# A change to a kernel

A Trainium2 kernel in Tile. Each change is traced through the code before it is run; then its result is given, and at the end why.

## The inputs

From the reference program:

~~~python
D_MODEL = 1024
BATCH = 1
SEQ = 512
DEPTH = 2
N_META = 16
S5_GROUP = 16
S5_GROUPS = D_MODEL // S5_GROUP
S5_STATE = 64
N_HEADS = 16
HEAD_DIM = D_MODEL // N_HEADS
D_FF = ((8 * D_MODEL + 3 * 256 - 1) // (3 * 256)) * 256
Q_BLOCK = 128
N_A_LAYERS = DEPTH // 2
N_B_LAYERS = DEPTH - N_A_LAYERS
RMS_EPS = 1e-6
DT_MIN = 1e-3
DT_MAX = 1e-1
kernel_name = "s5_yoco_stickbreaking_hybrid"
_drawn_inputs = setup_inputs
def setup_inputs(seed: int = 0) -> dict:
    key = jax.random.key(seed)
    ks = jax.random.split(key, 24)
    f32 = jnp.float32
    G, P, C = S5_GROUPS, S5_STATE, S5_GROUP
    HD = N_HEADS * HEAD_DIM
    x = jax.random.normal(ks[0], (BATCH, SEQ, D_MODEL), f32)
    meta_tokens = jax.random.normal(ks[1], (N_META, D_MODEL), f32)
    norm_mix = 1.0 + 0.02 * jax.random.normal(ks[2], (DEPTH, D_MODEL), f32)
    norm_ffn = 1.0 + 0.02 * jax.random.normal(ks[3], (DEPTH, D_MODEL), f32)
    n_idx = jnp.arange(P, dtype=f32)
    s5_a_re = -0.5 + 0.01 * jax.random.normal(ks[4], (N_A_LAYERS, G, P), f32)
    s5_a_im = math.pi * n_idx + 0.01 * jax.random.normal(ks[5], (N_A_LAYERS, G, P), f32)
    s5_log_dt = jax.random.uniform(ks[6], (N_A_LAYERS, G), f32, math.log(DT_MIN), math.log(DT_MAX))
    s5_b_re = jax.random.normal(ks[7], (N_A_LAYERS, G, P, C), f32) * (2 * C) ** -0.5
    s5_b_im = jax.random.normal(ks[8], (N_A_LAYERS, G, P, C), f32) * (2 * C) ** -0.5
    s5_c_re = jax.random.normal(ks[9], (N_A_LAYERS, G, C, P), f32) * P ** -0.5
    s5_c_im = jax.random.normal(ks[10], (N_A_LAYERS, G, C, P), f32) * P ** -0.5
    s5_d = jax.random.normal(ks[11], (N_A_LAYERS, D_MODEL), f32)
    s5_w_glu = jax.random.normal(ks[12], (N_A_LAYERS, D_MODEL, 2 * D_MODEL), f32) * D_MODEL ** -0.5
    norm_kv = 1.0 + 0.02 * jax.random.normal(ks[13], (D_MODEL,), f32)
    w_kv = jax.random.normal(ks[14], (D_MODEL, 2 * HD), f32) * D_MODEL ** -0.5
    w_q = jax.random.normal(ks[15], (N_B_LAYERS, D_MODEL, HD), f32) * D_MODEL ** -0.5
    w_o = jax.random.normal(ks[16], (N_B_LAYERS, HD, D_MODEL), f32) * HD ** -0.5
    w_ffn_in = jax.random.normal(ks[17], (DEPTH, D_MODEL, 2 * D_FF), f32) * D_MODEL ** -0.5
    w_ffn_out = jax.random.normal(ks[18], (DEPTH, D_FF, D_MODEL), f32) * D_FF ** -0.5
    norm_final = 1.0 + 0.02 * jax.random.normal(ks[19], (D_MODEL,), f32)
    return {"x": x, "meta_tokens": meta_tokens, "norm_mix": norm_mix, "norm_ffn": norm_ffn,
            "s5_a_re": s5_a_re, "s5_a_im": s5_a_im, "s5_log_dt": s5_log_dt,
            "s5_b_re": s5_b_re, "s5_b_im": s5_b_im, "s5_c_re": s5_c_re, "s5_c_im": s5_c_im,
            "s5_d": s5_d, "s5_w_glu": s5_w_glu, "norm_kv": norm_kv, "w_kv": w_kv,
            "w_q": w_q, "w_o": w_o, "w_ffn_in": w_ffn_in, "w_ffn_out": w_ffn_out,
            "norm_final": norm_final}
def setup_inputs(seed=0):
    import zlib
    import numpy as np
    out = dict(_drawn_inputs(seed))
    spreads = {}
    factors = {'norm_mix': 5.137,
     'norm_ffn': 2.989,
     's5_a_re': 8.0,
     'norm_kv': 4.878,
     'norm_final': 2.846}
    for name, (base, spread) in spreads.items():
        noise = np.random.default_rng([zlib.crc32(name.encode()), seed]).standard_normal(out[name].shape)
        drawn = base * np.exp(spread * noise) if base else spread * noise
        out[name] = __import__('jax').numpy.asarray(drawn.astype(out[name].dtype))
    for name, factor in factors.items():
        out[name] = (out[name] * factor).astype(out[name].dtype)
    return out
~~~

## The kernel

This version passes the check below. Parts that the changes do not touch are left out, as marked.

~~~python
import math
from contextlib import ExitStack
import numpy as np
import concourse.bass as bass
import concourse.tile as tile
from concourse import mybir
from concourse._compat import with_exitstack
F32 = mybir.dt.float32
F32R = mybir.dt.float32r
BF16 = mybir.dt.bfloat16
I32 = mybir.dt.int32
ACTF = mybir.ActivationFunctionType
ALU = mybir.AluOpType
PSUM = bass.MemoryType.PSUM
DRAM = bass.MemoryType.DRAM
D = 1024
KD = D // 128
NTOK = 528
NREAL = 512
T = 8
NCH = NTOK // T
NG = 64
NPAIR = NG // 2
NST = 64
CH = 16
NH = 16
AHEAD = 2
PADW = (T - 1) * CH
N1F = 8
N1K = 4
HD = 64
DFF = 2816
KF = DFF // 128
EPS = 1e-6
MAGIC = 12582912.0
G_MIX0, G_FFN0, G_KV, G_MIX1, G_FFN1, G_FIN, G_D = range(7)
OFF = {0: 0, 1: 128, 2: 256, 3: 384}
@with_exitstack
def trunk_kernel(ctx, tc, xu, xn, prm, octp, gvec, c_id, c_rev, c_i16, c_blk, c_mask,
                 w_glu, w_in0, w_out0, w_kv, w_q, w_o, w_in1, w_out1, out):
    nc = tc.nc
    pe, dve, act, pool, sp = nc.tensor, nc.vector, nc.scalar, nc.gpsimd, nc.sync
    base = ctx.enter_context(tc.tile_pool(name="base", bufs=1))
    raw_p = ctx.enter_context(tc.tile_pool(name="wraw", bufs=3))
    wh_p = ctx.enter_context(tc.tile_pool(name="wh", bufs=3))
    wl_p = ctx.enter_context(tc.tile_pool(name="wl", bufs=3))
    rs_p = ctx.enter_context(tc.tile_pool(name="rs", bufs=1))
    x_p = ctx.enter_context(tc.tile_pool(name="xs", bufs=1))
    dram = ctx.enter_context(tc.tile_pool(name="dram", bufs=1, space=DRAM))
    h = [base.tile([128, NTOK], F32, tag=f"h{k}", name=f"h{k}") for k in range(KD)]
    gv = base.tile([128, 7, KD], F32, tag="gv", name="gv")
    ident = base.tile([128, 128], F32, tag="ident", name="ident")
    ones = base.tile([128, 128], F32, tag="ones", name="ones")
    epsc = base.tile([128, 1], F32, tag="epsc", name="epsc")
    steps = []
    def add_w(src, n, kt):
        for f in range(n):
            k0 = 0
            while k0 < kt:
                nk = min(8, kt - k0)
                steps.append((src, f, k0, nk))
                k0 += nk
# ... lines 63 to 77 left out
    def w_load(n):
        while state["load"] <= min(n, len(steps) - 1):
            i = state["load"]
            src, f, k0, nk = steps[i]
            r = raw_p.tile([128, 8, 128], F32, tag="raw", name=f"raw{i}")
            sp.dma_start(out=r[:, 0:nk, :], in_=src[f, :, k0 * 128:(k0 + nk) * 128].rearrange("p (k m) -> p k m", m=128))
            raws[i] = r
            state["load"] += 1
    def w_split(n):
        while state["split"] <= min(n, len(steps) - 1):
            i = state["split"]
            w_load(i + 2)
            src, f, k0, nk = steps[i]
            r = raws.pop(i)[:, 0:nk, :]
            wh = wh_p.tile([128, 8, 128], F32R, tag="wh", name=f"wh{i}")
            wl = wl_p.tile([128, 8, 128], F32R, tag="wl", name=f"wl{i}")
            act.activation(out=wh[:, 0:nk, :], in_=r, func=ACTF.Copy)
            dve.tensor_tensor(out=wl[:, 0:nk, :], in0=r, in1=wh[:, 0:nk, :], op=ALU.subtract)
            splits[i] = (wh, wl)
            state["split"] += 1
    def w_next():
        i = state["use"]
        w_split(i + AHEAD)
        state["use"] += 1
        return splits.pop(i), steps[i][3], steps[i][2]
    def mm_steps(ps, xh, xl, cols, first=True, last=True):
        (wh, wl), nk, k0 = w_next()
        for k in range(nk):
            kk = k0 + k
            for j, (w, x) in enumerate(((wh, xh), (wh, xl), (wl, xh))):
                for (pc, c0, n) in cols:
                    pe.matmul(ps[pc][:, 0:n], lhsT=w[:, k, :], rhs=x[kk][:, c0:c0 + n],
                              start=(first and k == 0 and j == 0), stop=(last and k == nk - 1 and j == 2))
            yield
    def mm_tile(ps, xh, xl, cols, first=True, last=True):
        for _ in mm_steps([ps[:, 0], ps[:, 1]], xh, xl, cols, first, last):
            pass
    COLS_A = [(0, 0, 264), (1, 264, 264)]
    def x_tiles(tag, n):
        a = [x_p.tile([128, n], F32R, tag=f"{tag}h{k}", name=f"{tag}h{k}") for k in range(KD)]
        b = [x_p.tile([128, n], F32R, tag=f"{tag}l{k}", name=f"{tag}l{k}") for k in range(KD)]
        return a, b
    def split_x(k, xh, xl, n, gain):
        if gain is None:
            act.activation(out=xh[k], in_=h[k][:, 0:n], func=ACTF.Copy)
            dve.tensor_tensor(out=xl[k], in0=h[k][:, 0:n], in1=xh[k], op=ALU.subtract)
        else:
            g = gv[:, gain, k:k + 1]
            act.activation(out=xh[k], in_=h[k][:, 0:n], func=ACTF.Copy, scale=g)
            dve.scalar_tensor_tensor(out=xl[k], in0=h[k][:, 0:n], scalar=g, in1=xh[k], op0=ALU.mult, op1=ALU.subtract)
    def ssq_add(k, ssq, n, eng=None):
        e = eng or pool
        if k == 0:
            e.tensor_tensor(out=ssq, in0=h[k][:, 0:n], in1=h[k][:, 0:n], op=ALU.mult)
        else:
            sq = rs_p.tile([128, NTOK], F32, tag="sq", name="sq")
            e.tensor_tensor(out=sq[:, 0:n], in0=h[k][:, 0:n], in1=h[k][:, 0:n], op=ALU.mult)
            e.tensor_tensor(out=ssq, in0=ssq, in1=sq[:, 0:n], op=ALU.add)
    def new_ssq(n):
        t = rs_p.tile([128, NTOK], F32, tag="ssq", name="ssq")
        return t[:, 0:n]
    def make_rstd(ps, ssq, n, tmp):
        m = n // 2
        r = rs_p.tile([128, NTOK], F32, tag="rstd", name="rstd")
        v, t = tmp
        for j in range(2):
            pe.matmul(ps[j][:, 0:m], lhsT=ones, rhs=ssq[:, j * m:(j + 1) * m], start=True, stop=True)
        for j in range(2):
            dve.tensor_scalar(out=v[:, j * m:(j + 1) * m], in0=ps[j][:, 0:m], scalar1=1.0 / D, scalar2=EPS, op0=ALU.mult, op1=ALU.add)
# ... lines 147 to 153 left out
        dve.tensor_tensor(out=rn, in0=rn, in1=t, op=ALU.mult)
        return r
    sp.dma_start(out=gv, in_=gvec)
    dve.memset(ones, 1.0)
    dve.memset(epsc, EPS)
    act.preload_act_table_set("trig_and_small")
    with ExitStack() as s5x:
        s5 = s5x.enter_context(tc.tile_pool(name="s5", bufs=1))
        psum = s5x.enter_context(tc.tile_pool(name="psA", bufs=3, space=PSUM))
        pstg = s5x.enter_context(tc.tile_pool(name="psS", bufs=1, space=PSUM))
        def bank2(name):
            return psum.tile([128, 2, 512], F32, tag="b2", name=name)
        def bank1(name):
            return pstg.tile([128, 512], F32, tag=name, name=name)
        ct = s5.tile([128, NPAIR, NCH], F32, tag="ct", name="ct")
        st = s5.tile([128, NPAIR, NCH], F32, tag="st", name="st")
        pr = s5.tile([128, 2, T + 1, NPAIR], F32, tag="pr", name="pr")
        y1 = s5.tile([128, T + 1, NPAIR, 2], F32, tag="y1", name="y1")
        y2 = s5.tile([128, T + 1, NPAIR, 2], F32, tag="y2", name="y2")
        m8 = s5.tile([128, NPAIR], F32, tag="m8", name="m8")
        rsu = s5.tile([128, NCH], F32, tag="rsu", name="rsu")
        dg = s5.tile([128, KD], F32, tag="dg", name="dg")
        i16 = s5.tile([128, CH], F32, tag="i16", name="i16")
        phc = [s5.tile([128, NCH, 8], I32, tag=f"part{j}", name=f"phc{j}") for j in range(4)]
        pha = s5.tile([128, NCH, 8], F32, tag="part4", name="pha")
        hpi = s5.tile([128, 1], F32, tag="hpi", name="hpi")
        rev = s5.tile([NCH, NCH], F32, tag="rev", name="rev")
        io1 = s5x.enter_context(tc.tile_pool(name="io1", bufs=1))
        io2 = s5x.enter_context(tc.tile_pool(name="io2", bufs=2))
        opd, uu, ett_, oo, stg, vps, ysbs, decs, es = {}, {}, {}, {}, {}, {}, {}, {}, {}
        def loads(o):
            p = io2.tile([128, 704], F32, tag="op", name="op")
            sp.dma_start(out=p, in_=octp[o])
            opd[o], uu[o] = p, h[o].rearrange("p (g c) -> p g c", g=8)
        def pb(o, comp):
            return pr[:, comp, 1:T, 4 * o:4 * o + 4].rearrange("p s a -> p a s").unsqueeze(3).to_broadcast([128, 4, T - 1, CH])
        def e_stage(o):
            p = opd[o]
            sb_, sc_ = bank1("sb"), bank1("sc")
            b_ = sb_[:, 0:128].rearrange("p (e q c) -> p e q c", e=2, q=4)
            dve.tensor_tensor(out=b_, in0=p[:, 0:128].rearrange("p (e q c) -> p e q c", e=2, q=4),
                              in1=p[:, 128:192].rearrange("p (q c) -> p q c", q=4).unsqueeze(1).to_broadcast([128, 2, 4, CH]), op=ALU.mult)
            act.activation(out=sc_[:, 0:256], in_=p[:, 192:448], func=ACTF.Copy)
            stg[o] = sc_
            et = io1.tile([128, 2, 4, T, CH], F32, tag="e", name="e")
            es[o] = et
            n = T - 1
            def vb(e):
                return b_[:, e].unsqueeze(2).to_broadcast([128, 4, n, CH])
            ta = io1.tile([128, 4, n, CH], F32, tag="ta", name="ta")
            tb = io1.tile([128, 4, n, CH], F32, tag="tb", name="tb")
            dve.tensor_tensor(out=et[:, 0, :, 1:], in0=vb(0), in1=pb(o, 0), op=ALU.mult)
            yield
            dve.tensor_tensor(out=ta, in0=vb(1), in1=pb(o, 1), op=ALU.mult)
            pool.tensor_tensor(out=et[:, 0, :, 1:], in0=et[:, 0, :, 1:], in1=ta, op=ALU.subtract)
            yield
            dve.tensor_tensor(out=et[:, 1, :, 1:], in0=vb(0), in1=pb(o, 1), op=ALU.mult)
            yield
            dve.tensor_tensor(out=tb, in0=vb(1), in1=pb(o, 0), op=ALU.mult)
            pool.tensor_tensor(out=et[:, 1, :, 1:], in0=et[:, 1, :, 1:], in1=tb, op=ALU.add)
            act.activation(out=et[:, :, :, 0, :], in_=b_, func=ACTF.Copy)
            yield
        def e_trans(o):
            et = es.pop(o)
            ep = bank2("ep")
            for e in range(2):
                for q in range(4):
                    pe.transpose(ep[:, e, 128 * q:128 * q + 128], et[:, e, q].rearrange("p s c -> p (s c)"), ident)
            ett = io1.tile([128, 2, 4, 128], F32, tag="et", name="et")
            for e in range(2):
                act.activation(out=ett[:, e], in_=ep[:, e].rearrange("p (q m) -> p q m", q=4), func=ACTF.Copy)
            ett_[o] = ett
        def v_mm(o):
            ett, u = ett_.pop(o), uu[o]
            vp = bank2("vp")
            for e in range(2):
                for g in range(8):
                    q, g2 = divmod(g, 2)
                    pe.matmul(vp[64 * g2:64 * g2 + 64, e, q * NCH:(q + 1) * NCH], lhsT=ett[:, e, q, 64 * g2:64 * g2 + 64],
                              rhs=u[:, g, :], start=True, stop=True)
            vps[o] = vp
        def u_stage(o):
            pool.tensor_tensor(out=uu[o], in0=uu[o], in1=rsu.unsqueeze(1).to_broadcast([128, 8, NCH]), op=ALU.mult)
            dec = io2.tile([128, 4, NCH], F32, tag="dec", name="dec")
            act.activation(out=dec, in_=m8[:, 4 * o:4 * o + 4].unsqueeze(2).to_broadcast([128, 4, NCH]), func=ACTF.Copy)
            pool.memset(dec[:, :, 0:1], 0.0)
            decs[o] = dec
        def drain(g):
            for _ in g:
                pass
        with tc.tile_pool(name="init", bufs=1) as ini:
            def sm(tag, shape=(128, NPAIR), dt=F32):
                return ini.tile(list(shape), dt, tag=tag, name=tag)
            pm = sm("pm", (128, 3, NPAIR))
            act.dma_start(out=pm, in_=prm)
            blk = sm("blk", (128, 128))
            act.dma_start(out=blk, in_=c_blk)
            for j in range(KD):
                sp.dma_start(out=h[j], in_=xu[:, 8 * j:8 * j + 8, :].rearrange("p g c -> p (g c)"))
                if j == 3:
                    loads(0)
            act.dma_start(out=ident, in_=c_id)
            act.dma_start(out=rev, in_=c_rev)
            act.dma_start(out=i16, in_=c_i16)
            rps = bank1("sb")
            sqs = []
            def square(j):
                sq = ini.tile([128, 8, NCH], F32, tag=f"sq{j}", name="sq")
                act.activation(out=sq, in_=h[j].rearrange("p (g c) -> p g c", g=8), func=ACTF.Square)
                sqs.append(sq)
            def fold(j):
                sr = ini.tile([128, NCH], F32, tag=f"sr{j}", name="sr")
                dve.tensor_reduce(out=sr, in_=sqs[j].rearrange("p g c -> p c g"), axis=mybir.AxisListType.X, op=ALU.add)
                pe.matmul(rps[:, 0:NCH], lhsT=blk, rhs=sr, start=(j == 0), stop=(j == KD - 1))
            are, aim, ldt = pm[:, 0, :], pm[:, 1, :], pm[:, 2, :]
            def exp_poly(dst, x, tg):
                t = sm(f"{tg}t")
                n = sm(f"{tg}n")
                p = sm(f"{tg}p")
                dve.tensor_scalar(out=x, in0=x, scalar1=-87.0, scalar2=88.0, op0=ALU.max, op1=ALU.min)
                dve.tensor_scalar(out=t, in0=x, scalar1=1.4426950408889634, scalar2=MAGIC + 127.0, op0=ALU.mult, op1=ALU.add)
                dve.tensor_scalar(out=n, in0=t, scalar1=MAGIC + 127.0, scalar2=None, op0=ALU.subtract)
                dve.scalar_tensor_tensor(out=x, in0=n, scalar=-0.693359375, in1=x, op0=ALU.mult, op1=ALU.add)
                dve.scalar_tensor_tensor(out=x, in0=n, scalar=2.12194440e-4, in1=x, op0=ALU.mult, op1=ALU.add)
                dve.tensor_scalar(out=t.bitcast(I32), in0=t.bitcast(I32), scalar1=23, scalar2=None, op0=ALU.logical_shift_left)
                dve.tensor_scalar(out=p, in0=x, scalar1=1.0 / 5040, scalar2=None, op0=ALU.mult)
                for c in (1.0 / 720, 1.0 / 120, 1.0 / 24, 1.0 / 6, 0.5, 1.0):
                    dve.scalar_tensor_tensor(out=p, in0=p, scalar=c, in1=x, op0=ALU.add, op1=ALU.mult)
                dve.scalar_tensor_tensor(out=dst, in0=p, scalar=1.0, in1=t, op0=ALU.add, op1=ALU.mult)
            dt = sm("dt")
            ang = sm("ang")
            kq = sm("kq")
            ph = sm("ph", (128, T + 1, NPAIR), I32)
            mg = sm("mg", (128, T + 1, NPAIR))
            xa = sm("xa")
            pool.memset(ph[:, 0, :], 0)
            for j in range(4):
# ... lines 291 to 296 left out
            dve.tensor_scalar(out=kq, in0=ang, scalar1=0.15915494309189535, scalar2=MAGIC, op0=ALU.mult, op1=ALU.add)
            dve.tensor_scalar(out=kq, in0=kq, scalar1=MAGIC, scalar2=None, op0=ALU.subtract)
            for c in (-6.28125, -0.0019350051879882812, -3.0199159819e-07):
                dve.scalar_tensor_tensor(out=ang, in0=kq, scalar=c, in1=ang, op0=ALU.mult, op1=ALU.add)
            dve.tensor_scalar(out=ang, in0=ang, scalar1=4294967296.0 / (2 * math.pi), scalar2=2147483520.0, op0=ALU.mult, op1=ALU.min)
            dve.tensor_scalar(out=ph[:, 1, :], in0=ang, scalar1=-2147483520.0, scalar2=None, op0=ALU.max)
            sc = float(np.nextafter(np.float32(2 * math.pi / 4294967296.0), np.float32(0)))
            cs = sm("cs", (128, T + 1, NPAIR))
            sn = sm("sn", (128, T + 1, NPAIR))
            def sincos():
                act.activation(out=sn, in_=ph, func=ACTF.Sin, scale=sc)
                act.activation(out=cs, in_=ph, func=ACTF.Abs)
                act.activation(out=cs, in_=cs, func=ACTF.Sin, scale=-sc, bias=hpi)
            def int_powers(p, cnt):
                w = p.shape[2]
                n = 2
                while n < cnt:
                    m = min(n, cnt - n)
                    pool.tensor_tensor(out=p[:, n, :], in0=p[:, n // 2, :], in1=p[:, n // 2, :], op=ALU.add)
                    if m > 1:
                        pool.tensor_tensor(out=p[:, n + 1:n + m, :], in0=p[:, 1:m, :],
                                           in1=p[:, n:n + 1, :].to_broadcast([128, m - 1, w]), op=ALU.add)
                    n += m
            for j in range(KD):
                square(j)
            int_powers(ph, T + 1)
            for j in range(4):
                pool.tensor_copy(phc[j][:, 1, :], ph[:, T, 8 * j:8 * j + 8])
                int_powers(phc[j], NCH)
            exp_poly(mg[:, 1, :], xa, "eb")
            sincos()
            n = 2
            while n <= T:
                m = n // 2
                dve.tensor_tensor(out=mg[:, m + 1:n + 1, :], in0=mg[:, 1:m + 1, :],
                                  in1=mg[:, m:m + 1, :].to_broadcast([128, m, NPAIR]), op=ALU.mult)
                n *= 2
            den = sm("den")
            t0 = sm("t0")
            fr = sm("fr")
            fi = sm("fi")
            am1 = sm("am1")
            dve.tensor_tensor(out=den, in0=are, in1=are, op=ALU.mult)
            dve.tensor_tensor(out=t0, in0=aim, in1=aim, op=ALU.mult)
            dve.tensor_tensor(out=den, in0=den, in1=t0, op=ALU.add)
            dve.reciprocal(out=den, in_=den)
            dve.tensor_tensor(out=pr[:, 0], in0=mg, in1=cs, op=ALU.mult)
            dve.tensor_tensor(out=pr[:, 1], in0=mg, in1=sn, op=ALU.mult)
            dve.tensor_copy(m8, mg[:, T, :])
            def tables(j):
                a = slice(8 * j, 8 * j + 8)
                act.activation(out=pha, in_=phc[j], func=ACTF.Abs)
                act.activation(out=ct[:, a], in_=pha.rearrange("p c a -> p a c"), func=ACTF.Sin, scale=-sc, bias=hpi)
                act.activation(out=st[:, a], in_=phc[j].rearrange("p c a -> p a c"), func=ACTF.Sin, scale=sc)
            def tables(j):
                a = slice(8 * j, 8 * j + 8)
                act.activation(out=pha, in_=phc[j], func=ACTF.Abs)
                act.activation(out=ct[:, a], in_=pha.rearrange("p c a -> p a c"), func=ACTF.Sin, scale=-sc, bias=hpi)
                act.activation(out=st[:, a], in_=phc[j].rearrange("p c a -> p a c"), func=ACTF.Sin, scale=sc)
            def rs_chain():
                for j in range(KD):
                    fold(j)
                    yield
                vv = sm("vv", (128, NCH))
                tt = sm("tt", (128, NCH))
                dve.tensor_scalar(out=vv, in0=rps[:, 0:NCH], scalar1=1.0 / D, scalar2=EPS, op0=ALU.mult, op1=ALU.add)
                yield
                dve.tensor_scalar(out=tt.bitcast(I32), in0=vv.bitcast(I32), scalar1=1, scalar2=None, op0=ALU.logical_shift_right)
                yield
                dve.tensor_scalar(out=rsu.bitcast(I32), in0=tt.bitcast(I32), scalar1=-1.0, scalar2=float(0x5F3759DF), op0=ALU.mult, op1=ALU.add)
                yield
                for _ in range(3):
                    dve.tensor_tensor(out=tt, in0=rsu, in1=rsu, op=ALU.mult)
                    yield
                    dve.scalar_tensor_tensor(out=tt, in0=tt, scalar=-0.5, in1=vv, op0=ALU.mult, op1=ALU.mult)
                    yield
                    dve.scalar_tensor_tensor(out=rsu, in0=tt, scalar=1.5, in1=rsu, op0=ALU.add, op1=ALU.mult)
                    yield
            def f_chain():
                dve.tensor_scalar(out=am1, in0=pr[:, 0, 1, :], scalar1=1.0, scalar2=None, op0=ALU.subtract)
                a_i = pr[:, 1, 1, :]
                yield
                dve.tensor_tensor(out=fr, in0=am1, in1=are, op=ALU.mult)
                dve.tensor_tensor(out=t0, in0=a_i, in1=aim, op=ALU.mult)
                yield
                dve.tensor_tensor(out=fr, in0=fr, in1=t0, op=ALU.add)
                dve.tensor_tensor(out=fi, in0=a_i, in1=are, op=ALU.mult)
                yield
                dve.tensor_tensor(out=fr, in0=fr, in1=den, op=ALU.mult)
                dve.tensor_tensor(out=t0, in0=am1, in1=aim, op=ALU.mult)
                yield
                dve.tensor_tensor(out=fi, in0=fi, in1=t0, op=ALU.subtract)
                yield
                dve.tensor_tensor(out=fi, in0=fi, in1=den, op=ALU.mult)
                yield
            def weave(*gens):
                gens = list(gens)
                while gens:
                    gens = [g for g in gens if next(g, 0) is None]
            weave(e_stage(0), rs_chain(), f_chain())
            e_trans(0)
            def fb(x):
                return x.unsqueeze(1).to_broadcast([128, T + 1, NPAIR])
            qr = sm("qr", (128, T + 1, NPAIR))
            qi = sm("qi", (128, T + 1, NPAIR))
            qt = sm("qt", (128, T + 1, NPAIR))
            dve.tensor_tensor(out=qr, in0=pr[:, 0], in1=fb(fr), op=ALU.mult)
            dve.tensor_tensor(out=qt, in0=pr[:, 1], in1=fb(fi), op=ALU.mult)
            dve.tensor_tensor(out=qr, in0=qr, in1=qt, op=ALU.subtract)
            dve.tensor_tensor(out=qi, in0=pr[:, 0], in1=fb(fi), op=ALU.mult)
            dve.tensor_tensor(out=qt, in0=pr[:, 1], in1=fb(fr), op=ALU.mult)
            dve.tensor_tensor(out=qi, in0=qi, in1=qt, op=ALU.add)
            for c0, c1 in ((0, 4), (4, NPAIR)):
                if c0:
                    tables(0)
                for g2 in range(2):
                    a = slice(64 * g2, 64 * g2 + 64)
                    act.activation(out=y1[0:64, :, c0:c1, g2], in_=qr[a, :, c0:c1], func=ACTF.Copy)
                    act.activation(out=y1[64:128, :, c0:c1, g2], in_=qi[a, :, c0:c1], func=ACTF.Copy, scale=-1.0)
                    act.activation(out=y2[0:64, :, c0:c1, g2], in_=qi[a, :, c0:c1], func=ACTF.Copy, scale=-1.0)
                    act.activation(out=y2[64:128, :, c0:c1, g2], in_=qr[a, :, c0:c1], func=ACTF.Copy, scale=-1.0)
            u_stage(0)
            v_mm(0)
            dve.tensor_tensor(out=dg, in0=gv[:, G_D, :], in1=gv[:, G_MIX0, :], op=ALU.mult)
        oc = s5x.enter_context(tc.tile_pool(name="oct", bufs=1))
        oc2 = s5x.enter_context(tc.tile_pool(name="oct2", bufs=2))
        oc3 = s5x.enter_context(tc.tile_pool(name="oct3", bufs=3))
        mtile = [oc.tile([128, 8, 128], F32, tag=f"m{i}", name=f"m{i}") for i in range(2)]
        stile = [oc.tile([128, 4, 2, NCH + 1], F32, tag=f"s{i}", name=f"s{i}") for i in range(2)]
        zpad = oc.tile([128, PADW], F32, tag="zpad", name="zpad")
        pool.memset(zpad, 0.0)
        rdt = [dram.tile([CH, 8, PADW + T * CH], F32, tag=f"rd{i}", name=f"rd{i}") for i in range(2)]
        for i in range(2):
            sp.dma_start(out=rdt[i][:, :, 0:PADW].rearrange("c g k -> g c k"), in_=zpad)
            pool.memset(stile[i][:, :, :, 0:1], 0.0)
        zh, zl = x_tiles("x", NTOK)
        def o_stage(o):
            c_ = stg.pop(o)
            n = T + 1
            def xb(i):
                return c_[:, 128 * i:128 + 128 * i].rearrange("p (g c) -> p g c", g=8).unsqueeze(2).to_broadcast([128, 8, n, CH])
            def yb(y):
                return y[:, :, 4 * o:4 * o + 4, :].rearrange("p s q e -> p (q e) s").unsqueeze(3).to_broadcast([128, 8, n, CH])
            ot = oc3.tile([128, 8, n, CH], F32, tag="ot", name="ot")
            to = oc.tile([128, 8, n, CH], F32, tag="to", name="to")
# ... lines 442 to 445 left out
        def r_mm(o):
            ot, p = oo[o], opd.pop(o)
            bb = p[:, 448:704].rearrange("p (g c) -> p g c", g=8)
            rp = bank2("rp")[:, 0]
            for q in range(4):
                for g2 in range(2):
                    pe.matmul(rp[32 * q:32 * q + 32, 0:128], lhsT=bb[:, 2 * q + g2, :],
                              rhs=ot[:, 2 * q + g2, 0:T, :].rearrange("p s c -> p (s c)"), start=(g2 == 0), stop=(g2 == 1))
            rsb = oc.tile([128, T * CH], F32, tag="rsb", name="rsb")
            act.activation(out=rsb, in_=rp[:, 0:128], func=ACTF.Copy, scale=gv[:, G_MIX0, o:o + 1])
            return rsb
        def m_dma(o, rsb):
            dve.scalar_tensor_tensor(out=rsb[:, 0:CH], in0=i16, scalar=dg[:, o:o + 1], in1=rsb[:, 0:CH], op0=ALU.mult, op1=ALU.add)
            rd = rdt[o % 2]
            sp.dma_start(out=rd[:, :, PADW:].rearrange("c g k -> g c k"), in_=rsb)
            src = bass.AP(rd.tensor, rd.offset, [[CH, T], [8 * (PADW + T * CH), CH], [PADW + T * CH, 8], [1, T * CH]])
            sp.dma_start(out=mtile[o % 2], in_=src)
        def rot(o):
            vp = vps.pop(o)
            v = vp[:, :, 0:4 * NCH].rearrange("p e (q c) -> p e q c", q=4)
            cb = ct[:, 4 * o:4 * o + 4, :].unsqueeze(1).to_broadcast([128, 2, 4, NCH])
            sb = st[:, 4 * o:4 * o + 4, :].unsqueeze(1).to_broadcast([128, 2, 4, NCH])
            dec = decs.pop(o)
            def t4(tag):
                return oc.tile([128, 2, 4, NCH], F32, tag=tag, name=tag)
            t1, t2 = t4("t1"), t4("t2")
            dve.tensor_tensor(out=t1, in0=v, in1=cb, op=ALU.mult)
            dve.tensor_tensor(out=t2, in0=v, in1=sb, op=ALU.mult)
            yield
            dve.tensor_tensor(out=t1[:, 0], in0=t1[:, 0], in1=t2[:, 1], op=ALU.add)
            dve.tensor_tensor(out=t1[:, 1], in0=t1[:, 1], in1=t2[:, 0], op=ALU.subtract)
            yield
            w = t4("w")
            for e in range(2):
                dve.tensor_tensor_scan(out=w[:, e].rearrange("p a c -> p (a c)"), data0=dec.rearrange("p a c -> p (a c)"),
                                       data1=t1[:, e].rearrange("p a c -> p (a c)"), initial=0.0, op0=ALU.mult, op1=ALU.add)
            yield
            t1, t2 = t4("t1"), t4("t2")
            dve.tensor_tensor(out=t1, in0=w, in1=cb, op=ALU.mult)
            dve.tensor_tensor(out=t2, in0=w, in1=sb, op=ALU.mult)
            yield
            s = stile[o % 2]
            for g2 in range(2):
                a = slice(64 * g2, 64 * g2 + 64)
                dve.tensor_tensor(out=s[0:64, :, g2, 1:], in0=t1[a, 0], in1=t2[a, 1], op=ALU.subtract)
                dve.tensor_tensor(out=s[64:128, :, g2, 1:], in0=t1[a, 1], in1=t2[a, 0], op=ALU.add)
        def y_mm(o):
            u, ot, m, s = uu.pop(o), oo.pop(o), mtile[o % 2], stile[o % 2]
            yp = bank2("yp")
            ysb = oc.tile([NCH, T, 8, CH], F32, tag="ysb", name="ysb")
            for b in range(2):
                for g in range(4 * b, 4 * b + 4):
                    q, g2 = divmod(g, 2)
                    yo = yp[0:NCH, b, 128 * (g % 4):128 * (g % 4) + 128]
                    pe.matmul(yo, lhsT=u[:, g, :], rhs=m[:, g, :], start=True, stop=False)
                    pe.matmul(yo, lhsT=s[:, q, g2, 0:NCH], rhs=ot[:, g, 1:, :].rearrange("p s c -> p (s c)"), start=False, stop=True)
                act.activation(out=ysb.rearrange("p t (b g) c -> p b g t c", b=2)[:, b], in_=yp[0:NCH, b].rearrange("p (g t c) -> p g t c", g=4, t=T), func=ACTF.Copy)
            ysbs[o] = ysb
        def z_out(o):
            ysb = ysbs.pop(o)
            zp = bank2("zp")
            for t in range(T - 1, -1, -1):
                s_ = T - 1 - t
                pe.transpose(zp[:, s_ // 4, (s_ % 4) * NCH:(s_ % 4 + 1) * NCH], ysb[:, t].rearrange("p g c -> p (g c)"), rev)
            zf = oc2.tile([128, NCH, T], F32, tag="zf", name="zf")
            for b in range(2):
                act.activation(out=zf.rearrange("p a s -> p s a")[:, 4 * b:4 * b + 4], in_=zp[:, b, 0:4 * NCH].rearrange("p (s a) -> p s a", s=4), func=ACTF.Gelu_apprx_tanh)
            zff = zf.rearrange("p a s -> p (a s)")
            act.activation(out=zh[o], in_=zff, func=ACTF.Copy)
            zfs[o] = zff
        def z_low(o):
            dve.tensor_tensor(out=zl[o], in0=zfs.pop(o), in1=zh[o], op=ALU.subtract)
        part = []
        zfs = {}
        def glu1():
            for f in range(N1F):
                ps = bank2("pg1")
                yield from mm_steps([ps[:, 0], ps[:, 1]], zh, zl, COLS_A)
                t = s5.tile([128, 2, 264], F32, tag=f"part{f}", name=f"part{f}")
                act.activation(out=t, in_=ps[:, :, 0:264], func=ACTF.Copy)
                part.append(t)
        g1 = glu1()
        def fill(n):
            for _ in range(n):
                next(g1, None)
        loads(1)
        o_stage(0)
        for i in range(0, KD + 3):
# ... lines 534 to 546 left out
            if 0 < a + 1 < KD:
                loads(a + 1)
            gens = ([rot(i)] if ini_ else []) + ([e_stage(a)] if ina else [])
            st_ = 0
            while gens:
                gens = [g for g in gens if next(g, 0) is None]
                st_ += 1
                if st_ == 2 and ini_:
                    m_dma(i, rsb)
            if fl:
                fill(4)
            if ina:
                e_trans(a)
            if 0 <= b - 1 < KD:
                z_low(b - 1)
# ... lines 562 to 570 left out
        for f in range(KD):
            pv, pg = bank2("pv"), bank2("pg")
            mm_tile(pv, zh, zl, COLS_A)
            mm_tile(pg, zh, zl, COLS_A)
            sg = oc.tile([128, 2, 264], F32, tag=("t1", "t2", "w")[f % 3], name="sg")
            if 2 * f < N1F:
                dve.tensor_tensor(out=part[2 * f + 1], in0=part[2 * f + 1], in1=pg[:, :, 0:264], op=ALU.add)
                act.activation(out=sg, in_=part[2 * f + 1], func=ACTF.Sigmoid)
                dve.tensor_tensor(out=part[2 * f], in0=part[2 * f], in1=pv[:, :, 0:264], op=ALU.add)
                dve.tensor_tensor(out=sg, in0=sg, in1=part[2 * f], op=ALU.mult)
            else:
                act.activation(out=sg, in_=pg[:, :, 0:264], func=ACTF.Sigmoid)
# ... lines 583 to 585 left out
    def ffn(xh, xl, n, cols, ssq, gain_out, ssq_out, xo):
        m = n // 2
        with ExitStack() as fx:
            hp_ = fx.enter_context(tc.tile_pool(name="hid", bufs=1))
            ft = fx.enter_context(tc.tile_pool(name="ft", bufs=2))
            psum = fx.enter_context(tc.tile_pool(name="psF", bufs=4, space=PSUM))
            def bank2(name):
                return psum.tile([128, 2, 512], F32, tag="b2", name=name)
            hh = [hp_.tile([128, n], F32R, tag=f"hh{k}", name=f"hh{k}") for k in range(KF)]
            hl = [hp_.tile([128, n], F32R, tag=f"hl{k}", name=f"hl{k}") for k in range(KF)]
            rstd = None
            for f in range(KF):
                if len(cols) == 2:
                    pg, pu = bank2("pg"), bank2("pu")
                    mm_tile(pg, xh, xl, cols)
                    mm_tile(pu, xh, xl, cols)
                    ga, ua = pg[:, :, 0:m], pu[:, :, 0:m]
                    shp = lambda t: t.rearrange("p (a b) -> p a b", a=2)
                else:
                    pgu = bank2("pgu")
                    mm_tile(pgu, xh, xl, [(0, 0, n)])
                    mm_tile(pgu, xh, xl, [(1, 0, n)])
                    ga, ua = pgu[:, 0, 0:n], pgu[:, 1, 0:n]
                    shp = lambda t: t
                if rstd is None:
                    rp = bank2("rp")
                    rstd = make_rstd([rp[:, 0], rp[:, 1]], ssq, n, [ft.tile([128, n], F32, tag=x, name=x) for x in ("g", "s")])
                rv = shp(rstd[:, 0:n])
                g_ = ft.tile([128, n], F32, tag="g", name="g")
                s_ = ft.tile([128, n], F32, tag="s", name="s")
# ... lines 616 to 619 left out
                act.activation(out=hh[f], in_=s_, func=ACTF.Copy)
                dve.tensor_tensor(out=hl[f], in0=s_, in1=hh[f], op=ALU.subtract)
            for d in range(KD):
                ps = bank2("po")
                c = cols
                mm_tile(ps, hh, hl, c, True, False)
                mm_tile(ps, hh, hl, c, False, False)
                mm_tile(ps, hh, hl, c, False, True)
                if len(cols) == 2:
                    hv = h[d][:, 0:n].rearrange("p (a b) -> p a b", a=2)
# ... lines 630 to 642 left out
    with ExitStack() as ax:
        ac = ax.enter_context(tc.tile_pool(name="ac", bufs=1))
        qk = ax.enter_context(tc.tile_pool(name="qk", bufs=2))
        pz = ax.enter_context(tc.tile_pool(name="pz", bufs=2, space=PSUM))
        pw = ax.enter_context(tc.tile_pool(name="pw", bufs=2, space=PSUM))
        pj = ax.enter_context(tc.tile_pool(name="pj", bufs=3, space=PSUM))
        pp = ax.enter_context(tc.tile_pool(name="pp", bufs=1, space=PSUM))
        def bank(pool_, tag):
            return pool_.tile([128, 512], F32, tag=tag, name=tag)
        mask = ac.tile([128, 128], BF16, tag="mask", name="mask")
        idb = ac.tile([128, 128], BF16, tag="idb", name="idb")
        mtmp = ac.tile([128, NTOK], F32, tag="kf", name="mtmp")
# ... lines 655 to 657 left out
        xqh = [ac.tile([128, NREAL], F32R, tag=f"xqh{k}", name=f"xqh{k}") for k in range(KD)]
        xql = [ac.tile([128, NREAL], F32R, tag=f"xql{k}", name=f"xql{k}") for k in range(KD)]
        of = [ac.tile([128, NREAL], F32, tag=f"of{k}", name=f"of{k}") for k in range(KD)]
        khl, qhh, ql, vhl = {}, {}, {}, {}
        rb = []
        def scaled(ps, src_ps):
            dve.tensor_tensor(out=ps[:, 0:264], in0=src_ps[0][:, 0:264], in1=rb[0][:, 0:264], op=ALU.mult)
            dve.tensor_tensor(out=ps[:, 264:528], in0=src_ps[1][:, 0:264], in1=rb[0][:, 264:528], op=ALU.mult)
        def proj_k(hp):
            ps = [bank(pj, "pj"), bank(pj, "pj")]
            yield from mm_steps(ps, kvh, kvl, COLS_A)
            if not rb:
                rp = [bank(pz, "z"), bank(pz, "z")]
                rb.append(make_rstd(rp, ssq2, NTOK, [ac.tile([128, NTOK], F32, tag=x, name=x) for x in ("kf", "ob")]))
                act.preload_act_table_set("sigmoid_and_others")
            kf = ac.tile([128, NTOK], F32, tag="kf", name="kf")
            scaled(kf, ps)
            for hh_ in range(2):
                t = qk.tile([128, NTOK], F32R, tag=f"k{hh_}", name=f"k{hh_}")
                a, b = 64 * hh_, 64 - 64 * hh_
                act.activation(out=t[a:a + 64], in_=kf[a:a + 64], func=ACTF.Copy)
                dve.tensor_tensor(out=t[b:b + 64], in0=kf[a:a + 64], in1=t[a:a + 64], op=ALU.subtract)
                khl[2 * hp + hh_] = t
        def proj_q(hp):
            ps = bank(pj, "pj")
            yield from mm_steps([ps], xqh, xql, [(0, 0, NREAL)])
            qf = ac.tile([128, NTOK], F32, tag="kf", name="qf")[:, 0:NREAL]
            dve.scalar_tensor_tensor(out=qf, in0=ps, scalar=0.125, in1=rb[0][:, 0:NREAL], op0=ALU.mult, op1=ALU.mult)
            tl = qk.tile([128, NREAL], F32R, tag="ql", name="ql")
            for hh_ in range(2):
                th = qk.tile([128, NREAL], F32R, tag=f"qh{hh_}", name=f"qh{hh_}")
                a, b = 64 * hh_, 64 - 64 * hh_
                act.activation(out=th[a:a + 64], in_=qf[a:a + 64], func=ACTF.Copy)
                act.activation(out=th[b:b + 64], in_=qf[a:a + 64], func=ACTF.Copy)
                dve.tensor_tensor(out=tl[a:a + 64], in0=qf[a:a + 64], in1=th[a:a + 64], op=ALU.subtract)
                qhh[2 * hp + hh_] = th
            ql[hp] = tl
        def proj_v(hp):
            ps = [bank(pj, "pj"), bank(pj, "pj")]
            yield from mm_steps(ps, kvh, kvl, COLS_A)
            vf = ac.tile([128, NTOK], F32, tag="kf", name="vf")
            scaled(vf, ps)
            vp0, vp1 = bank(pw, "w"), bank(pw, "w")
            for kt in range(4):
                pe.transpose(vp0[:, 128 * kt:128 * kt + 128], vf[:, 128 * kt:128 * kt + 128], ident)
            pe.transpose(vp1[0:16, 0:128], vf[:, 512:528], ident)
            t = qk.tile([128, 5, 2, 128], F32R, tag="v", name="vhl")
            s0 = vp0.rearrange("p (k e x) -> p k e x", k=4, e=2)
            s1 = vp1[0:16, 0:128].rearrange("p (e x) -> p e x", e=2)
            act.activation(out=t[:, 0:4, :, 0:64], in_=s0, func=ACTF.Copy)
            dve.tensor_tensor(out=t[:, 0:4, :, 64:128], in0=s0, in1=t[:, 0:4, :, 0:64], op=ALU.subtract)
            act.activation(out=t[0:16, 4, :, 0:64], in_=s1, func=ACTF.Copy)
            dve.tensor_tensor(out=t[0:16, 4, :, 64:128], in0=s1, in1=t[0:16, 4, :, 0:64], op=ALU.subtract)
            vhl[hp] = t
        units, wts = {}, {}
        BLOCKS = {0: [(0, 0, 0, 512, True)], 1: [(0, 1, 128, 400, True), (400, 0, 512, 16, False)],
                  2: [(0, 2, 256, 272, True), (272, 3, 384, 144, True)]}
        UN = (512, 416, 416)
        def att_z(hd, i):
# ... lines 717 to 719 left out
            for off, b, k0, nn, masked in BLOCKS[i]:
                o_ = z[:, off:off + nn]
                q0 = 128 * b
                pe.matmul(o_, lhsT=qhh[hd][:, q0:q0 + 128], rhs=khl[hd][:, k0:k0 + nn], start=True, stop=False)
                if masked:
                    pe.matmul(z[:, off:off + 128], lhsT=idb, rhs=mask, start=False, stop=False)
                pe.matmul(o_, lhsT=ql[hp][a:a + 64, q0:q0 + 128], rhs=khl[hd][a:a + 64, k0:k0 + nn], start=False, stop=True)
            be = qk.tile([128, n], F32, tag=f"be{i}", name=f"be{i}")
            ga = ac.tile([128, n], F32, tag=f"ga{i}", name=f"ga{i}")
            act.activation(out=ga, in_=z[:, 0:n], func=ACTF.Sigmoid, scale=-1.0)
            act.activation(out=be, in_=z[:, 0:n], func=ACTF.Sigmoid)
            def scan(c0, c1, init):
                dve.tensor_tensor_scan(out=ga[:, c0:c1], data0=ga[:, c0:c1], data1=ga[:, c0:c1], initial=init, op0=ALU.mult, op1=ALU.bypass)
# ... lines 733 to 745 left out
        def att_t(hd, gi):
            ca, cb, cc_ = (units[hd, i] for i in range(3))
            def src(kt, b):
                n = 128 if kt < 4 else 16
                if b == 0:
                    return ca[:, 128 * kt:128 * kt + n] if kt < 4 else cb[:, 400:416]
                if b == 1:
                    return cb[:, 128 * (kt - 1):128 * (kt - 1) + n]
                if b == 2:
                    return cc_[:, 128 * (kt - 2):128 * (kt - 2) + n]
                return cc_[:, 272 + 128 * (kt - 3):272 + 128 * (kt - 3) + n]
# ... lines 757 to 766 left out
            th = ac.tile([128, off], F32R, tag=f"wh{gi}", name="wth")
            tl = ac.tile([128, off], F32R, tag=f"wl{gi}", name="wtl")
# ... lines 769 to 771 left out
        def att_pv(hd):
            hp, hh_ = divmod(hd, 2)
            ps = bank(pp, "pv")
            seq = [(kt, i) for kt in (3, 2, 1, 0, 4) for i in range(2)]
            for j, (kt, i) in enumerate(seq):
                gi, off, n = wts[hd, kt]
                np_ = 16 if kt == 4 else 128
                pe.matmul(ps[:, 0:n], lhsT=vhl[hp][0:np_, kt, hh_, :], rhs=wts[hd, "t", gi][i][0:np_, off:off + n],
                          start=(j == 0), stop=(j == len(seq) - 1))
            ob = ac.tile([128, NTOK], F32, tag="ob", name="ob")[0:64, 0:NREAL]
            act.activation(out=ob, in_=ps[64:128], func=ACTF.Copy)
            dve.tensor_tensor(out=of[hp][64 * hh_:64 * hh_ + 64], in0=ps[0:64], in1=ob, op=ALU.add)
        def micro(w):
            ev = {}
            z, p = w - 2, w - 3
            if 0 <= z < NH:
                for i, s_ in enumerate((0, 2, 4)):
                    ev.setdefault(s_, []).append(lambda i=i: att_z(z, i))
            if 0 <= p < NH:
                for g, s_ in enumerate((1, 3, 5, 7)):
                    ev.setdefault(s_, []).append(lambda g=g: att_t(p, g))
                ev.setdefault(11, []).append(lambda: att_pv(p))
            return ev
        oh, ol = [None] * KD, [None] * KD
        opend = []
        def osplit(k):
            oh[k] = x_p.tile([128, NREAL], F32R, tag=f"xh{k}", name=f"oh{k}")
            ol[k] = x_p.tile([128, NREAL], F32R, tag=f"xl{k}", name=f"ol{k}")
            act.activation(out=oh[k], in_=of[k], func=ACTF.Copy)
            dve.tensor_tensor(out=ol[k], in0=of[k], in1=oh[k], op=ALU.subtract)
        def o_steps(d):
            ps = bank(pj, "pj")
            yield from mm_steps([ps], oh, ol, [(0, 0, NREAL)])
            opend.append((d, ps))
        def all_steps():
            for hp in range(KD):
                yield from proj_k(hp)
                if hp == 0:
                    for k in range(KD):
                        g = gv[:, G_MIX1, k:k + 1]
                        act.activation(out=xqh[k], in_=h[k][:, 0:NREAL], func=ACTF.Copy, scale=g)
                        dve.scalar_tensor_tensor(out=xql[k], in0=h[k][:, 0:NREAL], scalar=g, in1=xqh[k], op0=ALU.mult, op1=ALU.subtract)
                yield from proj_q(hp)
                yield from proj_v(hp)
# ... lines 816 to 838 left out
    with tc.tile_pool(name="fin", bufs=3) as fin, tc.tile_pool(name="psE", bufs=1, space=PSUM) as psE:
        rp = psE.tile([128, 2, 512], F32, tag="rp", name="rp")
        r = make_rstd([rp[:, 0], rp[:, 1]], ssq4, NREAL, [fin.tile([128, NREAL], F32, tag="o", name="o") for _ in range(2)])
        for d in range(KD):
            t = fin.tile([128, NREAL], F32, tag="o", name="o")
            dve.scalar_tensor_tensor(out=t, in0=h[d][:, 0:NREAL], scalar=gv[:, G_FIN, d:d + 1], in1=r[:, 0:NREAL], op0=ALU.mult, op1=ALU.mult)
            sp.dma_start(out=out[d], in_=t)
def _build(tc, *args):
    with tc.manual_schedule():
        trunk_kernel(tc, *args)
def _pack(i):
# ... lines 850 to 856 left out
    def gp(m):
        m = m.reshape((NPAIR, 2, NST) + m.shape[2:])
        return m.transpose((1, 2, 0) + tuple(range(3, m.ndim))).reshape((128, NPAIR) + m.shape[3:])
# ... lines 860 to 866 left out
    def dup(x, y):
        return np.concatenate([x.transpose(1, 0, 2), y.transpose(1, 0, 2)], 0)
# ... lines 869 to 879 left out
    o["c_i16"] = c(np.tile(np.eye(CH, dtype=f), (8, 1)))
# ... lines 881 to 883 left out
    def pw(w, order=None):
        kt, n = w.shape[0] // 128, w.shape[1] // 128
        p = w.reshape(kt, 128, n, 128).transpose(2, 1, 0, 3).reshape(n, 128, kt * 128)
        return c(p if order is None else p[order])
    def inter(n):
        return [j for f_ in range(n) for j in (f_, f_ + n)]
# ... lines 890 to 898 left out
_ORDER = ["xu", "xn", "prm", "octp", "gvec", "c_id", "c_rev", "c_i16", "c_blk", "c_mask",
          "w_glu", "w_in0", "w_out0", "w_kv", "w_q", "w_o", "w_in1", "w_out1"]
def kernel(**inputs):
# ... lines 902 to 908 left out
    for name in _ORDER:
        arrays[f"in_{name}"] = packed[name]
        args.append(nc.dram_tensor(f"in_{name}", packed[name].shape, _mybir.dt.float32, kind="ExternalInput").ap())
    args.append(nc.dram_tensor("out_0", (KD, 128, NREAL), _mybir.dt.float32, kind="ExternalOutput").ap())
# ... lines 913 to 918 left out
~~~

## The check

Each version is built for the chip and then run in the instruction-level simulator with its race detector on. The run must end, and the outputs must be finite and agree with the reference within bounds. A version can fail by a data race, a semaphore race, a deadlock, NaN or inf, wrong values, a read of memory that it has not written, or a refusal by the build. The simulator fills memory that was never written with NaN and refuses most reads of bytes that still belong to an earlier tile. Tile gives a tile its slot at its first write; tiles of one tag take their slots in the order in which the code first writes them, while other ready work may be reordered; a deadlock over slots is found when the kernel is built.

## Change 1, to the kernel above

~~~diff
--- before.py
+++ after.py
@@ -255,16 +255,20 @@
             act.dma_start(out=ident, in_=c_id)
             act.dma_start(out=rev, in_=c_rev)
             act.dma_start(out=i16, in_=c_i16)
-            rps = bank1("sb")
+            rps = bank2("rps")[:, 0]
             sqs = []
             def square(j):
                 sq = ini.tile([128, 8, NCH], F32, tag=f"sq{j}", name="sq")
                 act.activation(out=sq, in_=h[j].rearrange("p (g c) -> p g c", g=8), func=ACTF.Square)
                 sqs.append(sq)
             def fold(j):
+                if j < 5:
+                    for g in range(8):
+                        pe.matmul(rps[:, 0:NCH], lhsT=blk, rhs=sqs[j][:, g, :], start=(j == 0 and g == 0), stop=False)
+                    return
                 sr = ini.tile([128, NCH], F32, tag=f"sr{j}", name="sr")
                 dve.tensor_reduce(out=sr, in_=sqs[j].rearrange("p g c -> p c g"), axis=mybir.AxisListType.X, op=ALU.add)
-                pe.matmul(rps[:, 0:NCH], lhsT=blk, rhs=sr, start=(j == 0), stop=(j == KD - 1))
+                pe.matmul(rps[:, 0:NCH], lhsT=blk, rhs=sr, start=False, stop=(j == KD - 1))
             are, aim, ldt = pm[:, 0, :], pm[:, 1, :], pm[:, 2, :]
             def exp_poly(dst, x, tg):
                 t = sm(f"{tg}t")
@@ -317,14 +321,19 @@
                         pool.tensor_tensor(out=p[:, n + 1:n + m, :], in0=p[:, 1:m, :],
                                            in1=p[:, n:n + 1, :].to_broadcast([128, m - 1, w]), op=ALU.add)
                     n += m
-            for j in range(KD):
+            for j in range(4):
                 square(j)
+                fold(j)
             int_powers(ph, T + 1)
-            for j in range(4):
+            def chunk_phase(j):
                 pool.tensor_copy(phc[j][:, 1, :], ph[:, T, 8 * j:8 * j + 8])
                 int_powers(phc[j], NCH)
+            chunk_phase(0)
             exp_poly(mg[:, 1, :], xa, "eb")
             sincos()
+            for j in range(4, KD):
+                square(j)
+            fold(4)
             n = 2
             while n <= T:
                 m = n // 2
@@ -354,7 +363,7 @@
                 act.activation(out=ct[:, a], in_=pha.rearrange("p c a -> p a c"), func=ACTF.Sin, scale=-sc, bias=hpi)
                 act.activation(out=st[:, a], in_=phc[j].rearrange("p c a -> p a c"), func=ACTF.Sin, scale=sc)
             def rs_chain():
-                for j in range(KD):
+                for j in range(5, KD):
                     fold(j)
                     yield
                 vv = sm("vv", (128, NCH))
@@ -393,19 +402,24 @@
                 gens = list(gens)
                 while gens:
                     gens = [g for g in gens if next(g, 0) is None]
-            weave(e_stage(0), rs_chain(), f_chain())
-            e_trans(0)
             def fb(x):
                 return x.unsqueeze(1).to_broadcast([128, T + 1, NPAIR])
-            qr = sm("qr", (128, T + 1, NPAIR))
-            qi = sm("qi", (128, T + 1, NPAIR))
-            qt = sm("qt", (128, T + 1, NPAIR))
-            dve.tensor_tensor(out=qr, in0=pr[:, 0], in1=fb(fr), op=ALU.mult)
-            dve.tensor_tensor(out=qt, in0=pr[:, 1], in1=fb(fi), op=ALU.mult)
-            dve.tensor_tensor(out=qr, in0=qr, in1=qt, op=ALU.subtract)
-            dve.tensor_tensor(out=qi, in0=pr[:, 0], in1=fb(fi), op=ALU.mult)
-            dve.tensor_tensor(out=qt, in0=pr[:, 1], in1=fb(fr), op=ALU.mult)
-            dve.tensor_tensor(out=qi, in0=qi, in1=qt, op=ALU.add)
+            def q_chain():
+                yield from f_chain()
+                dve.tensor_tensor(out=qr, in0=pr[:, 0], in1=fb(fr), op=ALU.mult)
+                yield
+                dve.tensor_tensor(out=qt, in0=pr[:, 1], in1=fb(fi), op=ALU.mult)
+                dve.tensor_tensor(out=qi, in0=pr[:, 0], in1=fb(fi), op=ALU.mult)
+                yield
+                dve.tensor_tensor(out=qr, in0=qr, in1=qt, op=ALU.subtract)
+                dve.tensor_tensor(out=qt, in0=pr[:, 1], in1=fb(fr), op=ALU.mult)
+                yield
+                dve.tensor_tensor(out=qi, in0=qi, in1=qt, op=ALU.add)
+            qr, qi, qt = (s5.tile([128, T + 1, NPAIR], F32, tag=f"part{5 + j}", name=f"q{j}") for j in range(3))
+            weave(e_stage(0), rs_chain(), q_chain())
+            e_trans(0)
+            for j in range(1, 3):
+                chunk_phase(j)
             for c0, c1 in ((0, 4), (4, NPAIR)):
                 if c0:
                     tables(0)
@@ -417,6 +431,7 @@
                     act.activation(out=y2[64:128, :, c0:c1, g2], in_=qr[a, :, c0:c1], func=ACTF.Copy, scale=-1.0)
             u_stage(0)
             v_mm(0)
+            chunk_phase(3)
             dve.tensor_tensor(out=dg, in0=gv[:, G_D, :], in1=gv[:, G_MIX0, :], op=ALU.mult)
         oc = s5x.enter_context(tc.tile_pool(name="oct", bufs=1))
         oc2 = s5x.enter_context(tc.tile_pool(name="oct2", bufs=2))
~~~

### Trace

1. The diff in order.
   - Hunk 1: `rps` leaves PSUM tag `sb` for a `b2` tile, `bank2("rps")[:, 0]`. For j < 5, `fold` becomes eight PE matmuls on `sqs[j][:, g, :]`. For j = 5..7 it keeps the DVE reduce, now with `start=False`.
   - Hunk 2: squares 0..3 and folds 0..3 come first. `chunk_phase(0)` follows `int_powers(ph, T + 1)`, and squares 4..7 with `fold(4)` follow `sincos()`.
   - Hunk 3: `rs_chain` folds 5..7.
   - Hunk 4: the q arithmetic becomes `q_chain`. `qr`, `qi`, `qt` move from `ini` to `s5` tags `part5`..`part7`. `chunk_phase(1)` and `(2)` come after `e_trans(0)`.
   - Hunk 5: `chunk_phase(3)` comes after `v_mm(0)`.

2. PSUM space and the `rps` slot. `psA` holds 3 slots of two banks, 6 in all, and `psS` holds `sb` and `sc`, one each, for a total of 8. No bank is added. First writes under `b2` run `rps` (fold 0), `ep` (`e_trans(0)`), `vp` (`v_mm(0)`), so three slots serve three tiles. The fourth tile arises only in the main loop and can take the slot of `rps`. Its last reader is `dve.tensor_scalar(out=vv, in0=rps[:, 0:NCH], ...)`, issued inside the weave and dependent only on folds 0..7. No cycle arises.

3. Does the departure from `sb` disturb `e_stage(0)`? Its `sb_` now has the tag's first write, with no other tile of that tag before it. The later `e_stage(a)` takes the slot after `b_` of stage 0 is read. One wait disappears: fold matmuls no longer have to follow the release of `b_`. That wait guarded only the shared bank, which is no longer shared.

4. The accumulation group. Fold 0, g = 0 has `start=(j == 0 and g == 0)` true, and g = 1..7 add. Folds 1..3 issue 24 more with start false. Fold 4 issues 8. Folds 5, 6 and 7 add one each, the last with `stop=(j == KD - 1)` true. That makes 43 matmuls, one start and one stop. Could another start clear the written bits in between? According to the Trainium skill's PSUM page, a first matmul clears the 2 KiB bank it targets, in the quadrants it writes. Printed PE work before fold 7 is folds only, since `e_trans(0)` is emitted after the weave and writes a different slot. The partial sums survive.

5. Is the value the same? `sq` is `[128, 8, NCH]`. The old route reduced over g and then multiplied by `blk`. The new one multiplies each `[128, 66]` slice by `blk` and sums over g in PSUM. The map is linear, so only fp32 rounding order differs. Operands: `lhsT=blk` is `[128, 128]` F32 in SBUF, `rhs` is 66 contiguous F32 columns, and the output is 66 columns at the start of a bank. All are legal for TensorE.

6. Index coverage and list order. `square` appends to `sqs`. The first loop appends 0, 1, 2, 3, each before its `fold(j)`. The second appends 4..7 and then `fold(4)` reads `sqs[4]`. `rs_chain` reads 5, 6, 7. Every index is folded once. Tags `sq{j}` are distinct, so no slot is reused. `blk` is loaded by `act.dma_start(out=blk, in_=c_blk)` before any fold.

7. Does `u_stage(0)` overwrite `h[0]` too early? `uu[0]` is a view of `h[0]`, scaled in place on Pool. `square(0)` reads it and is issued earlier, so the tile dependency orders the write after that read. `rsu` is complete once `rs_chain` ends: three iterations all inside the weave, which empties its list before returning.

8. `chunk_phase` timing. It reads `ph[:, T, 8j:8j+8]`, row 8, written by `int_powers(ph, T + 1)`: n = 2 writes rows 2 and 3, n = 4 writes 4..7, n = 8 writes 8. All `chunk_phase` calls come after. For `phc`, `int_powers` with cnt 66 writes 2..65 from row 1 upward: n = 2, 4, 8, 16, 32 reach row 63, then n = 64, m = 2 writes 64 and 65. Row 0 must come from elsewhere. The body of the `for j in range(4):` after `pool.memset(ph[:, 0, :], 0)` is left out, and the diff leaves it alone.

9. Are the phases read before they exist? `tables(0)` is called at c0 = 4, after `chunk_phase(0)`. It reads `phc[0]` only. Callers of `tables(1)` to `tables(3)` are not in the printed lines. Every printed line between the old place and the end of the `ini` block calls only `tables(0)`, and the left-out loop lines follow `chunk_phase(3)`. `rot(0)` uses `ct` entries 0..3, within `tables(0)`'s 0..7.

10. `chunk_phase(3)` reads `ph`, an `ini` tile, near the end of the `with` block. Its indentation equals that of `u_stage(0)`, so the pool is open. Later `oct` tiles that inherit those bytes wait for that Pool copy, and the copy waits only on earlier Pool work. `phc[3]` itself is in `s5` and outlives `ini`.

11. The new tags for `qr`, `qi`, `qt`. Each is 9 × 32 × 4 = 1152 bytes per partition. `glu1` later puts `[128, 2, 264]` F32, 2112 bytes, under the same tags. A tag's slot takes the larger size, so `s5` keeps its size while `ini` loses 3456 bytes. Does `part5` of `glu1` land on live q data? The first write of `part5` is its Copy in `glu1`, started by `fill` in the main loop. The last reads of `qr` and `qi` are the `y1`/`y2` copies, on ACT and earlier. `qt` is last read by the final add. The releases precede with no reverse wait.

12. `q_chain` names and order. `qr, qi, qt` are bound before `weave(...)` first runs the generator, and `fb` is defined above. `f_chain` finishes `fr`, then `fi`, before the chain goes on. Then: `qr = pr0*fr`; `qt = pr1*fi`, `qi = pr0*fi`; `qr -= qt`; `qt = pr1*fr`; `qi += qt`. The subtraction consumes the old `qt` before it is rewritten, so the results match the old block. The last add has no yield after it, but the final `next(g, 0)` runs it and then returns 0, which removes the generator.

13. Does the interleaving touch shared scratch? `e_stage(0)` writes `e`, `ta`, `tb` and the PSUM tiles `sb_` and `sc_`; `rs_chain` writes `sr`, `rps`, `vv`, `tt`, `rsu`; `q_chain` writes `am1`, `fr`, `fi`, `t0` and the q tiles. `pr` is read only. `den` is complete before the weave. The sets are disjoint. On DVE, the Trainium skill's Vector engine page says neighbouring dependent operations need a semaphore; these go through tracked tiles, so the waits are generated.

14. Could in-order queues block each other? ACT: squares 0..3 need `h` loads; `sincos()` needs `ph` from Pool, whose `int_powers` needs `ph[:, 1, :]` from DVE; squares 4..7 follow. DVE before `sincos` (`exp_poly` and the printed angle lines) reads nothing from squares or folds. PE waits on ACT only. Pool `chunk_phase(0)` waits on Pool. DVE's `pr` waits on `sincos`, already queued ahead on ACT of anything that needs `pr`. The graph runs forward.

15. Weighing. No printed line yields a fault. The riskiest new access is the long group in `rps`, with five folds moved ahead of the rest. It is closed by `start=(j == 0 and g == 0)` together with a bank of its own from `bank2("rps")[:, 0]`. The reuse of `part5`..`part7` is second, closed by the `y1`/`y2` copies issued before any `glu1` write. The forecast is that this version builds and agrees with the reference.

Verdict before the run: it passes the check (chance of passing: 90 in 100).

### Result

The version passed the check.

## Why change 1 passed

A near version deadlocked:

~~~text
DeadlockException: Deadlock detected!
Tile sb_298 (needed by I-300, InstTensorTensor from kernel.py::194) is waiting for a slot of tag 'sb' (without tag= or offset=, a tile's tag is its name) of pool 'psS' (bufs=1); all of that tag's slots are held by sb_144.
If the tiles on a line above must be live at the same time, raise bufs= for their tag or give some of them another tag.
  line 928, in kernel: with _tile.TileContext(nc) as tc:
~~~

From that version to this one:

~~~diff
--- before.py
+++ after.py
@@ -256,5 +256,5 @@
             act.dma_start(out=rev, in_=c_rev)
             act.dma_start(out=i16, in_=c_i16)
-            rps = bank1("sb")
+            rps = bank2("rps")[:, 0]
             sqs = []
             def square(j):
~~~

The weak point was the PSUM slot of tag `sb`. Pool `psS` has `bufs=1`. Folds 0 to 4 now run before the weave, so `rps` is first written before the `b_` of `e_stage(0)`. Its remaining users, folds 5 to 7 and `dve.tensor_scalar(out=vv, in0=rps[:, 0:NCH], ...)`, come inside the weave after the first step of `e_stage(0)`. That first step opens with the DVE write of `b_`.

With `rps = bank1("sb")`, that write waits for a release that needs later work of the same in-order DVE queue: the fold reduces and `vv`. The message says that `sb_298`, needed by an `InstTensorTensor`, waits while `sb_144` holds the slot; these are likely `sb_` and `rps`.

`rps = bank2("rps")[:, 0]` removes the wait: tag `b2` has three slots, and `rps`, `ep` and `vp` take them. The earlier kernel was safe with `bank1("sb")` because `e_stage(0)` wrote `sb_` before `fold(0)`; `rps` waited for `b_`, whose readers did not need the folds' matmuls. That slots are given at first write comes from the check's text; that they are held until the last access fits the message.

On a chip. No chip run of this version is shown, and a pass in the simulator leaves that open.

The trace in hindsight. The passing outcome was reached for partly the right reason. Steps 2 and 3 decided it: they give `rps` a `b2` slot and say `sb_` has "the tag's first write". Step 3 describes only the wait of the old order, folds behind `b_`. It does not see that the moved folds would turn that wait round into a cycle, which the near version shows.

Step 14 is false in "PE waits on ACT only": folds 5 to 7 wait for `sr` from the DVE `tensor_reduce`, and `blk` comes by DMA. The recount of step 4 stands: 40 plus 3 matmuls make 43.

Steps 8 and 9 rested partly on left-out lines, for row 0 and the later `tables` calls; the pass settles both in the simulator.

To carry over. When part of an accumulation moves ahead of another tile's first write in a single-slot tag, check whether the accumulator's remaining accesses are queued behind that write on the same engine.
